# AdaLN transformer block: sparse and block attention mixer, squared-ReLU feed-forward

A Trainium2 kernel in Tile, and a series of changes to it. Each change is traced through the code, then its result is given.

The kernel modulates 256 normalised tokens of width 2048, runs two attention mixers and a feed-forward layer, and adds gated residuals. A `Stream` lists units, each with at most a load into a `raw` tile, a prep, mostly on VectorE or ScalarE, and a main that issues the matmuls, so loads and preps run ahead of mains. Modulation vectors are formed by accumulating rows of `w_ada` scaled by columns of `csil` in a tile of 128 partitions, whose partitions are summed in `reduce()`. Most weights and activations are split into a float32r high part and a remainder, and three products per pair accumulate in PSUM, with five banks under tag `mm` and three under `sd`. The framework's dependency tracking orders every read behind the writes traced before it, and slots of one tag are handed out in the order of first writes.

## The inputs

The reference program's inputs, by name, type and shape:

~~~text
x: float32 [1, 256, 2048]
c: float32 [1, 2048]
w_ada: float32 [1, 2048, 12288]
b_ada: float32 [1, 12288]
pre_norm_mix: float32 [1, 2048]
post_norm_mix: float32 [1, 2048]
w_in: float32 [1, 2048, 5656]
cmp_k_pos: float32 [1, 32, 128]
cmp_k_w1: float32 [1, 4096, 128]
cmp_k_w2: float32 [1, 128, 128]
cmp_v_pos: float32 [1, 32, 128]
cmp_v_w1: float32 [1, 4096, 128]
cmp_v_w2: float32 [1, 128, 128]
w_o: float32 [1, 2048, 2048]
pre_norm_ffn: float32 [1, 2048]
post_norm_ffn: float32 [1, 2048]
w_up: float32 [1, 2048, 8192]
w_down: float32 [1, 8192, 2048]
~~~

## The kernel

This version passes the check below. Parts that the changes do not touch are left out, as marked.

~~~python
from contextlib import ExitStack
import numpy as np
import concourse.bacc as _bacc
import concourse.bass as bass
import concourse.tile as tile
from concourse import mybir
from concourse._compat import with_exitstack
from concourse.bass_utils import run_bass_kernel_spmd as _run
from concourse.masks import make_identity
F32 = mybir.dt.float32
F32R = mybir.dt.float32r
BF16 = mybir.dt.bfloat16
AF = mybir.ActivationFunctionType
ALU = mybir.AluOpType
AX = mybir.AxisListType
P = 128
T = 256
NT = T // P
D = 2048
KD = D // P
FF = 4 * D
KF = FF // P
HD = 128
NH = 8
NG = 2
HPG = NH // NG
EPS = 1e-6
NEG = -1e30
CLEN = 32
CSTR = 16
NCMP = 16
QSCALE = HD ** -0.5
ROPE_THETA = 10000.0
KC0 = NH * HD
KW0 = KC0 + 4 * NG * HD
GW = 3 * NH
WIDE = 2 * NG * HD + GW
MB0 = KW0 + WIDE
IN_COLS = MB0 + 3 * NH * HD
M_MODS = (2, 4, 4, 4, 2)
M_PLAIN = 2
M_DIRECT = (3, 7, 11)
F_MODS = (4, 4, 4, 4)
F_GROUPS = ((0, 4), (4, 8), (8, 12), (12, 16))
F_FIRST = 1
F_AT = (0, 1, 2)
GATE_K = 54
DOWN_SPARE = (61, 63)
MM_BANKS = 5
RAWBUFS = 5
WBUFS = 5
AHEAD = 4
class Unit:
    def __init__(self, load=None, prep=None, main=None, w=0, free=None):
        self.load, self.prep, self.main, self.w, self.free = load, prep, main, w, free
        self.rel = w
class Stream:
    def __init__(self):
        self.units = []
        self.side = []
        self.rate = 1
    def add(self, units):
        self.units.extend(units)
    def step(self, n=None):
        n = self.rate if n is None else n
        while self.side and n:
            try:
                next(self.side[0])
                n -= 1
            except StopIteration:
                self.side.pop(0)
    def drain(self):
        while self.side:
            self.step(1)
    def attend(self, gen, rate):
        self.side.append(gen)
        self.rate = rate
    def run(self):
        us = self.units
        nl = npr = raws = held = 0
        for j, u in enumerate(us):
# ... lines 82 to 104 left out
            raws -= u.free == "main"
def spread(base, extra, first, last):
    out = list(base[:first])
    n = len(extra)
    at = [first + (i * (last - first)) // max(n, 1) for i in range(n)]
    i = 0
    for j in range(first, len(base) + 1):
        while i < n and at[i] <= j:
            out.extend(extra[i])
            i += 1
        if j < len(base):
            out.append(base[j])
    while i < n:
        out.extend(extra[i])
        i += 1
    return out
@with_exitstack
def tile_adaln_block(ctx: ExitStack, tc: tile.TileContext, x, c, w_ada, b_ada, g_pm, g_qm, w_in,
# ... lines 123 to 126 left out
    cp = ctx.enter_context(tc.tile_pool(name="cp", bufs=1))
    accp = ctx.enter_context(tc.tile_pool(name="accp", bufs=16))
    stp = ctx.enter_context(tc.tile_pool(name="stp", bufs=16))
    wp = ctx.enter_context(tc.tile_pool(name="wp", bufs=WBUFS))
    gp = ctx.enter_context(tc.tile_pool(name="gp", bufs=1))
    sm = ctx.enter_context(tc.tile_pool(name="sm", bufs=2))
    psp = ctx.enter_context(tc.tile_pool(name="psp", bufs=1, space=bass.MemoryType.PSUM))
    def chunk(name):
        return accp.tile([P, NT, 512], F32, tag="acc", name=name)
    def bank(name):
        return psp.tile([P, 512], F32, tag="sd", bufs=8 - MM_BANKS, name=name)
    def mbank(name):
        return psp.tile([P, 512], F32, tag="mm", bufs=MM_BANKS, name=name)
    def pair(name, dt=F32):
        return stp.tile([P, 2, T], dt, tag="st", name=name)
    def rawtile(name):
        return wp.tile([P, 2048], F32, tag="raw", bufs=RAWBUFS, name=name)
    def sigmoid_parts(dst, src):
        nc.vector.tensor_scalar(dst, src, -87.0, None, ALU.max)
        nc.scalar.activation(dst, dst, AF.Exp, scale=-1.0)
        nc.vector.tensor_scalar(dst, dst, 1.0, None, ALU.add)
    ident = cp.tile([P, P], F32, name="ident")
    make_identity(nc, ident)
    mhalf = cp.tile([P, 1], F32, name="mhalf")
    nc.gpsimd.memset(mhalf, -0.5)
    one = cp.tile([P, 1], F32, name="one")
    nc.gpsimd.memset(one, 1.0)
    cola = cp.tile([P, P], F32, name="cola")
    colb = cp.tile([P, 64], F32, name="colb")
    csil = cp.tile([P, KD], F32, name="csil")
    stagea = accp.tile([P, P], F32, tag="acc", name="stagea")
    stageb = accp.tile([64, P], F32, tag="acc", name="stageb")
    stagec = accp.tile([16, P], F32, tag="acc", name="stagec")
    nc.scalar.dma_start(stagec, c.rearrange("b (r p) -> (b r) p", p=P))
    nc.scalar.dma_start(stagea[0:96, :], b_ada.rearrange("b (r p) -> (b r) p", p=P))
    nc.scalar.dma_start(stagea[96:112, :], g_pm.rearrange("b (r p) -> (b r) p", p=P))
    nc.scalar.dma_start(stagea[112:128, :], g_pf.rearrange("b (r p) -> (b r) p", p=P))
    with tc.high_priority():
        pc = bank("pconst0")
        nc.tensor.transpose(pc[:, 0:16], stagec, ident[0:16, 0:16])
        sigmoid_parts(csil, pc[:, 0:KD])
        nc.vector.reciprocal(csil, csil)
        nc.vector.tensor_mul(csil, csil, pc[:, 0:KD])
    def columns():
        pa = bank("pconst2")
        nc.tensor.transpose(pa[:, 0:P], stagea, ident)
        nc.vector.tensor_copy(cola, pa[:, 0:P])
        for i in (1, 4):
            scale = cola[:, i * KD:(i + 1) * KD]
            nc.vector.tensor_scalar(scale, scale, 1.0, None, ALU.add)
    onesr = cp.tile([P, P], F32R, name="onesr")
    identb = cp.tile([P, P], BF16, name="identb")
    sel4 = cp.tile([P, 32], F32, name="sel4")
    mask = cp.tile([P, NT, NCMP + T], BF16, name="mask")
    rp = cp.tile([P, NT, 2, HD], F32, name="rp")
    w2 = cp.tile([P, 2, HD], F32, name="w2")
    def mask_constants():
        maskf = accp.tile([P, NT, NCMP + T], F32, tag="acc", name="maskf")
        nc.gpsimd.memset(maskf, 0.0)
        for t in range(NT):
            nc.gpsimd.affine_select(
                out=maskf[:, t, 0:NCMP], in_=maskf[:, t, 0:NCMP], compare_op=ALU.is_ge, fill=NEG,
                base=t * P - (CLEN - 1), pattern=[[-CSTR, NCMP]], channel_multiplier=1)
            nc.gpsimd.affine_select(
                out=maskf[:, t, NCMP:], in_=maskf[:, t, NCMP:], compare_op=ALU.is_ge, fill=NEG,
                base=t * P, pattern=[[-1, T]], channel_multiplier=1)
        nc.scalar.copy(mask, maskf)
    def late_constants():
        nc.sync.dma_start(rp, rope)
        nc.sync.dma_start(w2[:, 0, :], ck_w2[0])
        nc.sync.dma_start(w2[:, 1, :], cv_w2[0])
        nc.sync.dma_start(stageb[0:32, :], ck_pos[0])
        nc.sync.dma_start(stageb[32:64, :], cv_pos[0])
        nc.scalar.activation(onesr, ident, AF.Identity, bias=1.0, scale=0.0)
        nc.scalar.copy(identb, ident)
        mask_constants()
# ... lines 203 to 210 left out
    def rstd_of(name, parts):
        r = sm.tile([P, 1], F32, tag="rstd", bufs=4, name=name)
        if parts.shape[1] > 1:
            nc.vector.tensor_reduce(r, parts, axis=AX.X, op=ALU.add)
            src = r
        else:
            src = parts
        nc.vector.tensor_scalar(r, src, 1.0 / D, EPS, ALU.mult, ALU.add)
        nc.gpsimd.tensor_tensor(r, r, mhalf, ALU.pow)
        return r
    def transposed(name, src, xt, t):
        for q in range(4):
            b = bank(f"{name}_{q}")
            for i in range(4):
                k = 4 * q + i
                nc.tensor.transpose(b[:, i * P:(i + 1) * P], src(k), ident)
            for j in range(2):
                nc.scalar.copy(xt[2 * q + j][:, :, t * P:(t + 1) * P],
                               b[:, j * 256:(j + 1) * 256].rearrange("p (k q) -> p k q", k=2))
    def gemv_units(name, c0, width, both, krows, acc, first, direct=None):
        units = []
        nj = 2 if both else 1
        for i in range(KD // krows):
            st = {}
            def load(i=i, st=st):
                st["raw"] = rawtile(f"{name}{i}")
                src = w_ada[i * krows * P:(i + 1) * krows * P, c0:c0 + nj * D].rearrange(
                    "(k p) (j c) -> p k j c", p=P, j=nj)[:, :, :, 0:width]
                v = st["raw"][:, 0:krows * nj * width].rearrange(
                    "p (k j c) -> p k j c", k=krows, j=nj)
                for kk in range(krows):
                    nc.sync.dma_start(v[:, kk], src[:, kk])
            def prep(i=i, st=st):
                n = nj * width
                if i == 0:
                    first()
                for kk in range(krows):
                    k = i * krows + kk
                    w = st["raw"][:, kk * n:(kk + 1) * n]
                    if direct is not None and k in M_DIRECT:
                        direct(k, w)
                        continue
                    if k == 0 and not acc.seeded:
                        nc.vector.tensor_scalar(acc.t, w, csil[:, 0:1], None, ALU.mult)
                        continue
                    step = n // (2 if acc.seeded else 1)
                    for j in range(0, n, step):
                        part = acc.t[:, j:j + step]
                        nc.vector.scalar_tensor_tensor(part, w[:, j:j + step], csil[:, k:k + 1],
                                                       part, ALU.mult, ALU.add)
            units.append(Unit(load, prep, None, free="prep"))
        return units
    class Acc:
        def __init__(self, seeded):
            self.seeded, self.t = seeded, None
    def mod_units(tag, k0, nk, xt, stat):
        name = f"mod{tag}{k0}"
        acc = Acc(False)
        base = 0 if tag == "m" else 3 * D
        b0, g0 = (0, 6 * KD) if tag == "m" else (3 * KD, 7 * KD)
        gcol = cola[:, g0:g0 + KD]
        bias = cola[:, b0:b0 + 2 * KD].rearrange("p (s k) -> p s k", s=2)
        W = nk * P
        def first():
            if tag == "f" and k0 == 0:
                acc.t = chunk(name).rearrange("p a b -> p (a b)")[:, 0:2 * W]
            else:
                acc.t = gp.tile([P, 2 * W], F32, tag="ga", name=name)
        ks = slice(k0, k0 + nk)
        sums = {}
        def column_sums(w, v, stop):
            if "b" not in sums:
                sums["b"] = bank(f"{name}t")
                nc.tensor.matmul(sums["b"][:, 0:2 * nk].rearrange("p (s k) -> p s k", s=2), ident,
                                 bias[:, :, ks], start=True, stop=False, skip_group_check=True)
            for i in range(2 * nk):
                nc.tensor.matmul(sums["b"][:, i:i + 1], w[:, i * P:(i + 1) * P], v,
                                 start=False, stop=stop, skip_group_check=True)
        def direct(k, w):
            column_sums(w, csil[:, k:k + 1], False)
        units = gemv_units(name, base + k0 * P, W, True, min(1024 // W, 4), acc, first,
                           direct if tag == "m" and k0 == 0 else None)
        def reduce():
            red = sm.tile([P, 2 * nk], F32, tag="red", bufs=3, name=f"{name}red")
            if tag == "f" or k0:
                with tc.high_priority():
                    for i0 in range(0, 2 * nk, 4):
                        n = min(4, 2 * nk - i0)
                        b = bank(f"{name}t{i0}")
                        for i in range(n):
                            nc.tensor.transpose(b[:, i * P:(i + 1) * P],
                                                acc.t[:, (i0 + i) * P:(i0 + i + 1) * P], ident)
                        nc.vector.tensor_reduce(red[:, i0:i0 + n],
                                                b[:, 0:n * P].rearrange("p (k q) -> p k q", k=n),
                                                axis=AX.X, op=ALU.add)
                    nc.vector.tensor_add(red.rearrange("p (s k) -> p s k", s=2),
                                         red.rearrange("p (s k) -> p s k", s=2), bias[:, :, ks])
                    nc.vector.tensor_mul(red[:, nk:], red[:, nk:], gcol[:, ks])
                return lambda k: (red[:, k - k0:k - k0 + 1], red[:, nk + k - k0:nk + k - k0 + 1])
            with tc.high_priority():
                column_sums(acc.t, one, True)
                b = sums["b"]
                nc.vector.tensor_mul(red[:, nk:], b[:, nk:2 * nk], gcol[:, ks])
                nc.vector.tensor_copy(red[:, 0:nk], b[:, 0:nk])
            return lambda k: (red[:, k - k0:k - k0 + 1], red[:, nk + k - k0:nk + k - k0 + 1])
        def main():
            of = reduce()
            with tc.high_priority():
                for k in range(k0, k0 + nk):
                    xv = xt[k // 2]
                    if tag == "m" and k0 == 0 and k % 2:
                        shift, scale = of(k)
                        nc.vector.tensor_scalar(xv[:, k % 2, :], xv[:, k % 2, :], scale, shift,
                                                ALU.mult, ALU.add)
                    else:
                        modulate(xv[:, k % 2, :], xv[:, k % 2, :], *of(k))
                    if k % 2 and not (tag == "m" and k < M_PLAIN):
                        stat[k // 2] = (pair(f"{name}hi{k}", F32R), pair(f"{name}lo{k}", F32R))
                        split2(xv, *stat[k // 2])
        last = Unit(None, None, main)
        last.reduce = reduce
        units.append(last)
        return [[u] for u in units]
    def modulate(dst, src, shift, scale):
        nc.scalar.activation(dst, src, AF.Identity, bias=shift, scale=scale)
    def split2(src, hi, lo):
        nc.scalar.copy(hi, src)
        nc.vector.tensor_sub(lo, src, hi.bitcast(F32))
    def gate_units(tag, gpost, hold, whole=True):
        name = f"gate{tag}"
        acc = Acc(True)
        base = 2 * D if tag == "m" else 5 * D
        def first():
            acc.t = gp.tile([P, D], F32, tag="ga", name=name)
            nc.gpsimd.memset(acc.t, 0.0)
            nc.sync.dma_start(acc.t[0:1, :], b_ada[:, base:base + D])
        units = gemv_units(name, base, D, False, 1, acc, first)
        st = {}
        def load():
            st["raw"] = rawtile(f"{name}post")
            nc.sync.dma_start(st["raw"], gpost.partition_broadcast(P))
        def part(q):
            b = bank(f"{name}b{q}")
            qs = slice(q * 512, (q + 1) * 512)
            hi, lo = (pair(f"{name}{n}{q}", F32R).rearrange("p a b -> p (a b)") for n in ("hi", "lo"))
            split2(acc.t[:, qs], hi, lo)
            nc.tensor.matmul(b, onesr, hi, start=True, stop=False)
            nc.tensor.matmul(b, onesr, lo, start=False, stop=True)
            nc.vector.tensor_mul(acc.t[:, qs], b, st["raw"][:, qs])
            hold["G"] = acc.t
        def main():
            for q in range(4):
                part(q)
        hold["part"] = part
        if whole:
            units.append(Unit(load, None, main, free="main"))
        else:
            units.append(Unit(load))
        return [[u] for u in units]
    def weight_units(name, wap, ks, col0, parts, stat, ps_of, done, spare=(), plain=0):
        ncol = parts[-1][0] + parts[-1][1]
        units = []
        for i0 in range(0, len(ks), 2):
            st = {}
            def load(i0=i0, st=st):
                st["raw"] = rawtile(f"{name}_{ks[i0]}")
                k = ks[i0]
                nc.sync.dma_start(
                    st["raw"][:, 0:2 * ncol].rearrange("p (k c) -> p k c", k=2),
                    wap[k * P:(k + 2) * P, col0:col0 + ncol].rearrange("(k p) c -> p k c", p=P))
            for kk in range(2):
                def prep(st=st, kk=kk, i0=i0):
                    hi, lo = split(st["raw"][:, kk * ncol:(kk + 1) * ncol], f"{name}_{ks[i0] + kk}",
                                   i0 + kk in spare)
                    st[kk] = (hi, lo)
                def half(t, st=st, kk=kk, i=i0 + kk):
# ... lines 387 to 403 left out
                    stream.step()
                def main(half=half):
                    for t in range(NT):
                        half(t)
# ... lines 408 to 414 left out
    def token_major(us, between=None, parts=1):
        halves = [u.half for u in us]
        def main():
            for t in range(NT):
                if t and parts > 1:
                    for n in range(parts):
                        for h in halves:
                            h(t, (n,))
                else:
                    for h in halves:
                        h(t)
                if between is not None:
                    between(t)
        for u in us[:-1]:
            u.main, u.rel = None, 0
        us[-1].main, us[-1].rel = main, sum(u.w for u in us)
    def split(src, name, spare=False):
        n = src.shape[1]
        pool, tags = (accp, ("acc", "acc")) if spare else (wp, ("whi", "wlo"))
        hi = pool.tile([P, 1024], F32R, tag=tags[0], name=f"{name}hi")
        lo = pool.tile([P, 1024], F32R, tag=tags[1], name=f"{name}lo")
        nc.scalar.copy(hi[:, 0:n], src)
        nc.vector.tensor_sub(lo[:, 0:n], src, hi[:, 0:n].bitcast(F32))
        return hi, lo
    def products(o, shi, slo, whi, wlo, first, last):
        nc.tensor.matmul(o, shi, whi, start=first, stop=False)
        nc.tensor.matmul(o, shi, wlo, start=False, stop=False)
        nc.tensor.matmul(o, slo, whi, start=False, stop=last)
    def banks(name):
        ps = {}
        def of(ci, t, first):
            if first:
                ps[ci, t] = mbank(f"{name}_{ci}_{t}")
            return ps[ci, t]
        return of
    xnm = []
    def x_units(t):
        st = {}
        def load():
            st["x"] = [chunk(f"x{t}{h}").rearrange("p a b -> p (a b)") for h in range(2)]
            with tc.high_priority():
                for h, v in enumerate(st["x"]):
                    nc.sync.dma_start(v, x[t * P:(t + 1) * P, h * 1024:(h + 1) * 1024])
        def prep():
            junk = gp.tile([P, D], F32, tag="ga", name=f"xj{t}")
            ss = sm.tile([P, 2], F32, tag="ss", name=f"xss{t}")
            for h, v in enumerate(st["x"]):
                nc.scalar.activation(junk[:, h * 1024:(h + 1) * 1024], v, AF.Square,
                                     accum_out=ss[:, h:h + 1])
            with tc.high_priority():
                r = rstd_of(f"xr{t}", ss)
                for v in st["x"]:
                    nc.vector.tensor_scalar(v, v, r, None, ALU.mult)
        def main():
            if t == 0:
                xnm.extend(pair(f"xnm{i}") for i in range(KD // 2))
            transposed(f"xt{t}", lambda k: st["x"][k // 8][:, (k % 8) * P:(k % 8 + 1) * P], xnm, t)
        u = Unit(None, prep, main)
        u.begin = load
        return u
    hstat = {}
    def hs(k, t):
        if k < M_PLAIN:
            return xnm[k // 2][:, k % 2, t * P:(t + 1) * P]
        hi, lo = hstat[k // 2]
        return hi[:, k % 2, t * P:(t + 1) * P], lo[:, k % 2, t * P:(t + 1) * P]
    mixctx = ctx.enter_context(ExitStack())
    mixp = mixctx.enter_context(tc.tile_pool(name="mixp", bufs=1))
    wide = mixp.tile([P, NT, WIDE], F32, name="wide")
    C2 = [(0, 512), (512, 512)]
    acc = {}
    blocks = {
        "kv": (KC0, C2, ("kcv", "ksv")),
        "kw": (KW0, [(0, WIDE // 2), (WIDE // 2, WIDE // 2)], None),
        "qn": (0, C2, ("qn0", "qn1")),
        "qm": (MB0, C2, ("qm0", "qm1")),
        "km": (MB0 + NH * HD, C2, ("km0", "km1")),
        "vm": (MB0 + 2 * NH * HD, C2, ("vm0", "vm1")),
    }
    begun = set()
    def in_done(name, dsts, parts):
        def done(ci, t, b):
            off, wd = parts[ci]
            if dsts is None:
                dst = wide[:, t, off:off + wd]
            else:
                n = dsts[ci]
                if n not in acc:
                    acc[n] = chunk(n)
                dst = acc[n][:, t, :]
            if (name, ci, t) not in begun:
                begun.add((name, ci, t))
                nc.scalar.copy(dst, b[:, 0:wd])
            else:
                nc.vector.tensor_add(dst, b[:, 0:wd], dst)
        return done
    kt = mixp.tile([P, NG, NCMP + 2 * T], F32, name="kt")
    vcn = mixp.tile([NCMP, NG, HD], F32, name="vcn")
    gates = mixp.tile([P, NT, GW], F32, name="gates")
    scmp = mixp.tile([P, HPG, NT, NCMP], F32, name="scmp")
    ot = {}
    def roped(dst, src, nh, t):
        tmp = accp.tile([P, 4, HD], F32, tag="acc", name="rtmp")
        cs = rp[:, t, 0, :].unsqueeze(1).to_broadcast([P, nh, HD])
        nc.vector.tensor_mul(dst, src, cs)
        h2 = HD // 2
        sw = tmp[:, 0:nh, :]
        for a in range(2):
            sn = rp[:, t, 1, a * h2:(a + 1) * h2].unsqueeze(1).to_broadcast([P, nh, h2])
            nc.vector.tensor_mul(sw[:, :, a * h2:(a + 1) * h2],
                                 src[:, :, (1 - a) * h2:(2 - a) * h2], sn)
        nc.vector.tensor_add(dst, dst, sw)
    def head_transposes(name, src, dst, scale=None):
        for hp in range(2):
            b = bank(f"{name}{hp}")
# ... lines 530 to 538 left out
    def four(ap):
        return ap.rearrange("p (h d) -> p h d", d=HD)
    def rope4(name, src):
        dst = chunk(name)
        for t in range(NT):
            roped(four(dst[:, t, :]), four(src[:, t, :]), 4, t)
        return dst
    xl = {}
    def cmp_inputs():
# ... lines 548 to 550 left out
        for which, src, off, pos in (("k", kr, 0, posk), ("v", acc["kcv"], NG * HD, posv)):
            ext = accp.tile([P, NG, T + CSTR], F32, tag="acc", name=f"cext{which}")
# ... lines 553 to 560 left out
            xs = accp.tile([P, CLEN, NG, NCMP], F32, tag="acc", name=f"xl{which}")
# ... lines 562 to 568 left out
    cps = {}
    def cmp_units(which, w1):
        units = []
        for half in range(2):
            st = {}
            def load(half=half, st=st):
                st["raw"] = rawtile(f"w1{which}{half}")
                nc.sync.dma_start(
                    st["raw"].rearrange("p (l h) -> p l h", h=HD),
                    w1[half * 2048:(half + 1) * 2048, :].rearrange("(l p) h -> p l h", p=P))
            def main(half=half, st=st):
                if half == 0:
                    cps[which] = bank(f"cps{which}")
                b = cps[which]
                for i in range(16):
                    l = half * 16 + i
                    j = l % 4
                    nc.tensor.matmul(b[32 * j:32 * j + 32, 0:HD],
                                     xl[which][:, l, :, :].rearrange("p g c -> p (g c)"),
                                     st["raw"][:, i * HD:(i + 1) * HD],
                                     start=l < 4, stop=l >= CLEN - 4, skip_group_check=True)
                if half == 1:
                    cmp_finish(which)
            units.append(Unit(load, None, main, free="main"))
        return units
    def cmp_finish(which):
        part = mixp.tile([P, HD], F32, tag="cpart", bufs=1, name=f"cpart{which}")
# ... lines 596 to 598 left out
        sh = mixp.tile([P, 32], F32, tag="csh", bufs=1, name=f"csh{which}")
# ... lines 600 to 628 left out
    def scores(b, t, o, q, keyt, lo, n, msk):
        nc.tensor.matmul(b[:, o:o + n], q, keyt, start=True, stop=False)
        nc.tensor.matmul(b[:, o + lo:o + n], identb, msk, start=False, stop=True)
    def softmax(b, spans, e, es, sums):
        nm = mixp.tile([P, 2], F32, tag="nm", bufs=4, name="nm")
        for i, (o, n) in enumerate(spans):
            nc.vector.tensor_reduce(nm[:, i:i + 1], b[:, o:o + n], axis=AX.X, op=ALU.max,
                                    negate=True)
        for i, (o, n) in enumerate(spans):
            nc.scalar.activation(e[:, es[i]:es[i] + n], b[:, o:o + n], AF.Exp,
                                 bias=nm[:, i:i + 1], accum_out=sums[:, i:i + 1])
    def pt_transposes(name, e, dst):
        b = bank(name)
        for i in range(3):
            nc.tensor.transpose(b[:, i * P:(i + 1) * P],
                                e[:, (0, 128, 256)[i]:(128, 256, 384)[i]], ident)
        nc.scalar.copy(dst, b[:, 0:384])
    def out_split(b, h):
        if h % 2 == 0:
            ot[h // 2] = (pair(f"othi{h}", F32R), pair(f"otlo{h}", F32R))
        hi, lo = ot[h // 2]
        nc.scalar.copy(hi[:, h % 2, :], b[:, 0:T])
        nc.vector.tensor_sub(lo[:, h % 2, :], b[:, 0:T], hi[:, h % 2, :].bitcast(F32))
    def pv(b, vs, pt, first, last):
        nc.tensor.matmul(b[:, 0:T], vs[0], pt[:, 0:T], start=first, stop=False)
        nc.tensor.matmul(b[:, P:T], vs[1], pt[:, T:T + P], start=False, stop=last)
    def nsa():
        qt, ee, pts, ss = {}, {}, {}, {}
        def q_part(g):
            r = rope4(f"qr{g}", acc[f"qn{g}"])
            yield
            qt[g] = accp.tile([P, HPG, T], F32, tag="acc", name=f"qt{g}")
            head_transposes(f"qt{g}", r, qt[g], QSCALE)
            yield
        def s_part(h):
            g, i = divmod(h, HPG)
            q = [qt[g][:, i, t * P:(t + 1) * P] for t in range(NT)]
            e = mixp.tile([P, 2, 384], F32, tag="ee", bufs=2, name=f"ee{h}")
            sums = mixp.tile([P, 2, NT], F32, tag="sums", bufs=3, name=f"sums{h}")
# ... lines 668 to 681 left out
        def t_part(h):
# ... lines 683 to 690 left out
            pt = accp.tile([P, 2, 384], F32, tag="acc", name=f"pt{h}")
# ... lines 692 to 696 left out
        def c_part(g):
            s8 = scmp.rearrange("p h t c -> p (h t) c")
            m = mixp.tile([P, HPG * NT], F32, tag="cm", bufs=1, name=f"cm{g}")
            w = mixp.tile([P, HPG, NT], F32, tag="cw", bufs=1, name=f"cw{g}")
# ... lines 701 to 712 left out
            pc = accp.tile([NCMP, HPG, T], F32, tag="acc", name=f"pc{g}")
# ... lines 714 to 748 left out
    def moba():
        qt, km, ee, pts, ss = {}, {}, {}, {}, {}
        def qk_part(g):
            r = rope4(f"mq{g}", acc[f"qm{g}"])
            yield
            qt[g] = accp.tile([P, HPG, T], F32, tag="acc", name=f"mqt{g}")
            head_transposes(f"mqt{g}", r, qt[g], QSCALE)
            yield
            r = rope4(f"mk{g}", acc[f"km{g}"])
            yield
            km[g] = accp.tile([P, HPG, T], F32, tag="acc", name=f"mkt{g}")
            head_transposes(f"mkt{g}", r, km[g])
            yield
        def s_part(h):
            g, i = divmod(h, HPG)
            e = mixp.tile([P, 384], F32, tag="ee", bufs=2, name=f"me{h}")
            sums = mixp.tile([P, NT], F32, tag="sums", bufs=3, name=f"ms{h}")
            b = bank(f"sm{h}")
            scores(b, 0, 0, qt[g][:, i, 0:P], km[g][:, i, 0:P], 0, P, mask[:, 0, NCMP:NCMP + P])
            scores(b, 1, P, qt[g][:, i, P:T], km[g][:, i, :], P, T, mask[:, 0, NCMP:NCMP + P])
            softmax(b, [(0, P), (P, T)], e, (0, P), sums)
            ee[h], ss[h] = e, sums
            yield
        def t_part(h):
            e, sums = ee.pop(h), ss.pop(h)
            nc.vector.reciprocal(sums, sums)
            for t in range(NT):
                es = slice(t * P, (t + 1) * P + t * P)
                nc.scalar.mul(e[:, es], e[:, es], sums[:, t:t + 1])
            pt = accp.tile([P, 384], F32, tag="acc", name=f"mp{h}")
            pt_transposes(f"mpt{h}", e, pt)
            pts[h] = pt
            yield
        def o_part(h):
            g, i = divmod(h, HPG)
            b = bank(f"om{h}")
            pv(b, [acc[f"vm{g}"][:, t, i * HD:(i + 1) * HD] for t in range(NT)], pts.pop(h),
               True, True)
            out_split(b, NH + h)
            yield
        yield from qk_part(0)
        for h in range(NH):
            yield from s_part(h)
            if h >= 1:
                yield from t_part(h - 1)
            if h == 1:
                yield from qk_part(1)
            if h >= 2:
                yield from o_part(h - 2)
        yield from t_part(NH - 1)
        yield from o_part(NH - 2)
        yield from o_part(NH - 1)
    gate_m, gate_f = {}, {}
    k0s = np.cumsum((0,) + M_MODS).tolist()
    mods = [mod_units("m", k0, n, xnm, hstat) for k0, n in zip(k0s, M_MODS)]
    xu = [x_units(0), x_units(1)]
    columns()
    gm = gate_units("m", g_qm, gate_m)
    def call(f):
        return [Unit(None, None, f)]
    def in_units(name, k0, k1):
        c0, parts, dsts = blocks[name]
        return weight_units(f"in_{name}{k0}", w_in, list(range(k0, k1)), c0, parts, hs,
                            banks(f"in_{name}{k0}"), in_done(name, dsts, parts), plain=M_PLAIN)
    def flat(lists):
        return [u for b in lists for u in b]
    turn0 = in_units("qm", 0, 6)
    turn1 = in_units("kv", 2, 10)
    turn2 = in_units("qm", 6, 14)
    m0 = flat(mods[0])
    load0 = m0[0].load
    def load_first():
        load0()
        for u in xu:
            u.begin()
    m0[0].load = load_first
    stream.add(xu + m0)
    base = flat(in_units(n, 0, 2) for n in ("kv", "kw", "qn", "vm", "km")) + turn0[:2]
    stream.add(spread(base, mods[1], 1, len(base) - 1))
    base = turn0[2:] + flat(in_units(n, 2, 6) for n in ("km", "vm", "qn", "kw")) + turn1[:4]
    base.insert(3, Unit(None, late_constants))
    stream.add(spread(base, mods[2], 0, len(base) - 3))
    base = turn1[4:] + flat(in_units(n, 6, 10) for n in ("kw", "qn", "vm", "km")) + turn2[:4]
    stream.add(spread(base, mods[3], 0, len(base) - 3))
    base = turn2[4:]
    per = [in_units(n, 10, 16) for n in ("kv", "kw", "qn")]
    stream.add(spread(base, mods[4], 0, len(base) - 1))
    w1 = cmp_units("k", ck_w1[0]) + cmp_units("v", cv_w1[0])
    base = per[0] + per[1] + call(cmp_inputs) + call(keys)
    base += spread(per[2], [[u] for u in w1], 2, len(per[2]))
    base += (call(lambda: stream.attend(nsa(), 2)) + in_units("qm", 14, 16)
             + in_units("km", 10, 16) + in_units("vm", 10, 16))
    stream.add(spread(base, gm[:3], len(base) - 8, len(base)))
    def os_(k, t):
        hi, lo = ot[k // 2]
        return hi[:, k % 2, t * P:(t + 1) * P], lo[:, k % 2, t * P:(t + 1) * P]
    oacc = {}
    osq = [sm.tile([P, 4], F32, name=f"osq{t}", bufs=1) for t in range(NT)]
    def o_done(half, grp):
        def done(ci, t, b):
            n = half * 2 + ci
            if n not in oacc:
                oacc[n] = chunk(f"oacc{n}")
            dst = oacc[n][:, t, :]
# ... lines 853 to 859 left out
    def o_units(grp):
        ks = list(range(grp * NH, (grp + 1) * NH))
        res = []
        for half in range(2):
            name = f"wo{grp}{half}"
            res += weight_units(name, w_o, ks, half * 1024, C2, os_, banks(name),
                                o_done(half, grp),
                                (1, 3, 5) if half and grp else ())
        return res
    xs = {}
    def xagain(t):
        def load():
            xs[t] = rawtile(f"xa{t}")
            nc.sync.dma_start(xs[t], x[t * P:(t + 1) * P, :])
        return Unit(load, None, None)
# ... lines 875 to 877 left out
    def fs(k, t):
        hi, lo = fstat[k // 2]
        return hi[:, k % 2, t * P:(t + 1) * P], lo[:, k % 2, t * P:(t + 1) * P]
    x2h = {"mod": {}}
    def keep_mod(k0, n, last):
        def main():
            f = last.reduce()
            x2h["mod"].update((k, f(k)) for k in range(k0, k0 + n))
        return [Unit(None, None, main)]
    first_mods = [g for k0, n, m in zip(k0s, F_MODS, ffn_mods[:F_FIRST])
                  for g in m[:-1] + [keep_mod(k0, n, m[-1][0])]]
    def open_x2():
        mixctx.close()
        x2p = ctx.enter_context(tc.tile_pool(name="x2p", bufs=1))
        x2h["x"] = x2p.tile([P, NT, D], F32, name="x2")
    def after_mixer(t):
# ... lines 894 to 900 left out
        with tc.high_priority():
            r = rstd_of(f"or{t}", osq[t])
            ss = sm.tile([P, 4], F32, tag="ss4", name=f"x2ss{t}")
            for n in range(4):
                cs = slice(n * 512, (n + 1) * 512)
                nc.vector.scalar_tensor_tensor(x2[:, t, cs], oacc[n][:, t, :], r, xs[t][:, cs],
                                               ALU.mult, ALU.add)
                nc.scalar.activation(xs[t][:, cs], x2[:, t, cs], AF.Square,
                                     accum_out=ss[:, n:n + 1])
            r2 = rstd_of(f"x2r{t}", ss)
            for q in range(4):
                cs = slice(q * 512, (q + 1) * 512)
                if q % 2:
                    nc.scalar.mul(xs[t][:, cs], x2[:, t, cs], r2)
                else:
                    nc.vector.tensor_scalar(xs[t][:, cs], x2[:, t, cs], r2, None, ALU.mult)
                b = bank(f"x2t{t}{q}")
                for i in range(4):
                    k = 4 * q + i
                    nc.tensor.transpose(b[:, i * P:(i + 1) * P], xs[t][:, k * P:(k + 1) * P],
                                        ident)
                ts_ = slice(t * P, (t + 1) * P)
                for j in range(2):
# ... lines 924 to 930 left out
                    for i in range(2):
                        modulate(xm[:, i, :], bv[:, i, :], *x2h["mod"][k + i])
                    hi, lo = fstat[k // 2]
                    split2(xm, hi[:, :, ts_], lo[:, :, ts_])
    o0, o1 = o_units(0), o_units(1)
    stream.add(call(stream.drain))
    extra = gm[3:] + first_mods
    stream.add(spread(call(lambda: stream.attend(moba(), 1)) + o0, extra[:17], 2, len(o0)))
    stream.add(call(stream.drain))
    token_major(o1[-8:], after_mixer)
    o1 = (spread(o1[:-8], extra[17:], 0, len(o1) - 12)
          + call(open_x2) + o1[-8:-3] + [xagain(0), xagain(1)] + o1[-3:])
    stream.add(o1 + [Unit(free="main"), Unit(free="main")])
    NB = FF // 1024
    facc = {}
    later = []
    def squares(n):
        f = facc[n]
        bs = []
        for j in range(2):
            b = bank(f"ft{n}{j}")
            for i in range(2):
                for t in range(NT):
                    nc.tensor.transpose(b[:, (2 * i + t) * P:(2 * i + t + 1) * P],
                                        f[:, t, (2 * j + i) * P:(2 * j + i + 1) * P], ident)
            bs.append(b)
        fv = f.rearrange("p a b -> p (a b)")
        for j in range(2):
            nc.scalar.activation(fv[:, j * 512:(j + 1) * 512], bs[j], AF.Square)
    def up_done(blk, g):
        def done(ci, t, b):
            n = blk * 2 + ci
            if n not in facc:
                facc[n] = chunk(f"facc{n}")
            dst = facc[n][:, t, :]
            if g == 0:
                nc.scalar.copy(dst, b)
            else:
                nc.vector.tensor_add(dst, b, dst)
            if g == len(F_GROUPS) - 1:
                nc.scalar.activation(dst, dst, AF.Relu)
                if t == NT - 1:
                    later.append(n)
        return done
    def later_unit():
        if later:
            squares(later.pop(0))
    gf = gate_units("f", g_qf, gate_f, False)
    for g, span in enumerate(F_GROUPS):
# ... lines 980 to 995 left out
        at = len(base) - 6
        stream.add(spread(base[:at], extra[:-1], start, at) + flat(extra[-1:])
                   + base[at:])
    fst, dps = {}, {}
    def fsplit(q):
        hi, lo = pair(f"fhi{q}", F32R), pair(f"flo{q}", F32R)
        f = facc[q // 2].rearrange("p a b -> p (a b)").rearrange("p (k q) -> p k q", k=4)
        f = f[:, 2 * (q % 2):2 * (q % 2) + 2, :]
        nc.scalar.copy(hi, f)
        nc.vector.tensor_sub(lo, f, hi.bitcast(F32))
        fst[q] = (hi, lo)
    fsq = [sm.tile([P, 4], F32, name=f"fsq{t}", bufs=1) for t in range(NT)]
    fg = {}
    def ends(k, n, t):
        q = k - GATE_K
        cut = n == t == 0
        return k == 0 or cut and 0 <= q < 4, k == KF - 1 or cut and 0 <= q + 1 < 4
    def part_done(q):
        if q == 0:
            fg[0] = chunk("fg0")
            nc.scalar.copy(fg[0][:, 0, :], dps[0, 0])
        else:
            nc.vector.tensor_add(fg[0][:, 0, :], dps[0, 0], fg[0][:, 0, :])
    def down_done(n, t, b):
        if n not in fg:
            fg[n] = chunk(f"fg{n}")
        if n == t == 0:
            b = fg[0][:, 0, :]
            nc.vector.tensor_add(b, dps[0, 0], b)
        junk = pair("junk").rearrange("p a b -> p (a b)")
        nc.scalar.activation(junk, b, AF.Square, accum_out=fsq[t][:, n:n + 1])
        nc.vector.tensor_mul(fg[n][:, t, :], b, gate_f["G"][:, n * 512:(n + 1) * 512])
    def finish(t):
        x2 = x2h["x"]
        with tc.high_priority():
            r = rstd_of(f"fr{t}", fsq[t])
        for n in range(4):
            cs = slice(n * 512, (n + 1) * 512)
            nc.vector.scalar_tensor_tensor(x2[:, t, cs], fg[n][:, t, :], r, x2[:, t, cs],
                                           ALU.mult, ALU.add)
            if t:
                nc.sync.dma_start(out[t * P:(t + 1) * P, cs], x2[:, t, cs])
        if t == 0:
            nc.sync.dma_start(out[0:P, :], x2[:, 0, :])
    def down_units(k):
        st = {}
        def load():
            st["raw"] = rawtile(f"dn{k}")
            nc.sync.dma_start(st["raw"], w_down[k * P:(k + 1) * P, :])
        def prep():
            if k % 2 == 0:
                fsplit(k // 2)
            st["w"] = [split(st["raw"][:, i * 1024:(i + 1) * 1024], f"dn{k}{i}",
                             k in DOWN_SPARE) for i in range(2)]
        def main():
            if k == 0:
                for t in range(NT):
                    for n in range(4):
                        own = (n, t) in ((0, 0), (3, 1), (2, 1))
                        dps[n, t] = (bank if own else mbank)(f"dps{n}{t}")
            q = k - GATE_K
            if 0 <= q < 4:
                half(1)
                gate_f["part"](q)
                dps[0, 0] = bank(f"dps00_{q}")
                half(0, (1, 2, 3, 0))
            else:
                half(0)
            if 0 <= q + 1 < 4:
                part_done(q + 1)
            if not 0 <= q < 4:
                half(1)
        def half(t, order=(0, 1, 2, 3)):
            hi, lo = fst[k // 2]
            ts_ = slice(t * P, (t + 1) * P)
            for n in order:
                whi, wlo = st["w"][n // 2]
                cs = slice((n % 2) * 512, (n % 2 + 1) * 512)
                products(dps[n, t], hi[:, k % 2, ts_], lo[:, k % 2, ts_], whi[:, cs],
                         wlo[:, cs], *ends(k, n, t))
                if k == KF - 1:
                    down_done(n, t, dps[n, t])
# ... lines 1078 to 1086 left out
def kernel(**inputs):
# ... lines 1088 to 1098 left out
    for n in names + ["rope"]:
        a = np.ascontiguousarray(tab if n == "rope" else inputs[n])
        arrays[f"in_{n}_dram"] = a
        args.append(nc.dram_tensor(f"in_{n}_dram", a.shape, mybir.dt.from_np(a.dtype),
                                   kind="ExternalInput").ap())
    args.append(nc.dram_tensor("out_0_dram", (1, T, D), F32, kind="ExternalOutput").ap())
# ... lines 1105 to 1109 left out
~~~

## The check

Each version is built for the chip and then run in the instruction-level simulator with its race detector on. The run must end, and the outputs must be finite and agree with the reference within bounds. A version can fail by a data race (a PSUM bank conflict among them), a semaphore race, a deadlock, NaN or inf, wrong values, a read of memory that it has not written, or a refusal by the build. The simulator fills memory that was never written with NaN and refuses most reads of bytes that still belong to an earlier tile. Tile gives a tile its slot at its first write; tiles of one tag take their slots in the order in which the code first writes them, while other ready work may be reordered; a deadlock over slots is found when the kernel is built.

## Change 1, to the kernel above

~~~diff
--- before.py
+++ after.py
@@ -292,7 +292,7 @@
                            direct if tag == "m" and k0 == 0 else None)
         def reduce():
             red = sm.tile([P, 2 * nk], F32, tag="red", bufs=3, name=f"{name}red")
-            if tag == "f" or k0:
+            if tag == "f" and k0:
                 with tc.high_priority():
                     for i0 in range(0, 2 * nk, 4):
                         n = min(4, 2 * nk - i0)
~~~

In `reduce()`, the branch condition becomes `tag == "f" and k0`, so later "m" groups and the first "f" group take the `column_sums` path instead of transposes and `tensor_reduce`. Two things are to be checked: whether `column_sums` adds bias and all of `acc.t` exactly once within the `sums["b"]` bank, and whether `red` holds the same shift and scale columns that the callers of `reduce()` expect.

The identity matmul on `bias[:, :, ks]` is issued once, under `if "b" not in sums`, with `start=True` over columns `0:2 * nk` and all 128 partitions. The Trainium skill's page "PSUM — Partial Sum Buffer" says that such a matmul clears the bank's written bits, overwrites and sets them on its columns, and that a matmul without the flag adds where the bit is set. So every `start=False` matmul adds to the bias.

Only the "m" group at `k0 == 0` has a `direct`: k = 3, 7 and 11 go to the bank and the other 13 rows to `acc.t`. In every other group `acc.t` holds all 16. `column_sums(acc.t, one, True)` then adds each of the `2 * nk` blocks of 128 columns once, so nothing is lost or doubled.

The load lays `acc.t` out as shift blocks, then scale blocks, and `bias` is ordered the same way, with `columns()` having added 1 to the scale. `red[:, 0:nk]` receives the shift and `red[:, nk:]` the scale times `gcol[:, ks]`. The lambda returns exactly those two columns, in the order `modulate` takes them.

Verdict: it passes the check.

Result: the version passed the check.

## Change 2, on top of change 1

~~~diff
--- before.py
+++ after.py
@@ -37,9 +37,9 @@
 WIDE = 2 * NG * HD + GW
 MB0 = KW0 + WIDE
 IN_COLS = MB0 + 3 * NH * HD
-M_MODS = (2, 4, 4, 4, 2)
+M_MODS = (2, 2, 4, 4, 4)
 M_PLAIN = 2
-M_DIRECT = (3, 7, 11)
+M_DIRECT = (3, 7, 11, 13, 15)
 F_MODS = (4, 4, 4, 4)
 F_GROUPS = ((0, 4), (4, 8), (8, 12), (12, 16))
 F_FIRST = 1
@@ -461,17 +461,15 @@
             for h, v in enumerate(st["x"]):
                 nc.scalar.activation(junk[:, h * 1024:(h + 1) * 1024], v, AF.Square,
                                      accum_out=ss[:, h:h + 1])
-            with tc.high_priority():
-                r = rstd_of(f"xr{t}", ss)
-                for v in st["x"]:
-                    nc.vector.tensor_scalar(v, v, r, None, ALU.mult)
+            r = rstd_of(f"xr{t}", ss)
+            for v in st["x"]:
+                nc.vector.tensor_scalar(v, v, r, None, ALU.mult)
         def main():
             if t == 0:
                 xnm.extend(pair(f"xnm{i}") for i in range(KD // 2))
             transposed(f"xt{t}", lambda k: st["x"][k // 8][:, (k % 8) * P:(k % 8 + 1) * P], xnm, t)
-        u = Unit(None, prep, main)
-        u.begin = load
-        return u
+        load()
+        return Unit(None, prep, main)
     hstat = {}
     def hs(k, t):
         if k < M_PLAIN:
@@ -803,6 +801,7 @@
     mods = [mod_units("m", k0, n, xnm, hstat) for k0, n in zip(k0s, M_MODS)]
     xu = [x_units(0), x_units(1)]
     columns()
+    stream.add(xu)
     gm = gate_units("m", g_qm, gate_m)
     def call(f):
         return [Unit(None, None, f)]
@@ -812,33 +811,27 @@
                             banks(f"in_{name}{k0}"), in_done(name, dsts, parts), plain=M_PLAIN)
     def flat(lists):
         return [u for b in lists for u in b]
-    turn0 = in_units("qm", 0, 6)
-    turn1 = in_units("kv", 2, 10)
-    turn2 = in_units("qm", 6, 14)
-    m0 = flat(mods[0])
-    load0 = m0[0].load
-    def load_first():
-        load0()
-        for u in xu:
-            u.begin()
-    m0[0].load = load_first
-    stream.add(xu + m0)
+    turn0 = in_units("qm", 0, 4)
+    turn1 = in_units("kv", 2, 8)
+    turn2 = in_units("qm", 4, 12)
+    stream.add(flat(mods[0]))
     base = flat(in_units(n, 0, 2) for n in ("kv", "kw", "qn", "vm", "km")) + turn0[:2]
-    stream.add(spread(base, mods[1], 1, len(base) - 1))
-    base = turn0[2:] + flat(in_units(n, 2, 6) for n in ("km", "vm", "qn", "kw")) + turn1[:4]
+    stream.add(spread(base, mods[1], 3, len(base) - 1))
+    base = turn0[2:] + flat(in_units(n, 2, 4) for n in ("km", "vm", "qn", "kw")) + turn1[:2]
     base.insert(3, Unit(None, late_constants))
-    stream.add(spread(base, mods[2], 0, len(base) - 3))
-    base = turn1[4:] + flat(in_units(n, 6, 10) for n in ("kw", "qn", "vm", "km")) + turn2[:4]
-    stream.add(spread(base, mods[3], 0, len(base) - 3))
-    base = turn2[4:]
-    per = [in_units(n, 10, 16) for n in ("kv", "kw", "qn")]
-    stream.add(spread(base, mods[4], 0, len(base) - 1))
+    stream.add(spread(base, mods[2], 0, len(base) - 2))
+    base = turn1[2:] + flat(in_units(n, 4, 8) for n in ("kw", "qn", "vm", "km")) + turn2[:4]
+    stream.add(spread(base, mods[3], 0, len(base) - 5))
+    base = turn2[4:] + in_units("km", 8, 12)
+    per = [in_units(n, 8, 16) for n in ("kv", "kw", "qn")]
+    stream.add(spread(base, mods[4][:-1], 0, len(base)))
+    stream.add(mods[4][-1])
     w1 = cmp_units("k", ck_w1[0]) + cmp_units("v", cv_w1[0])
     base = per[0] + per[1] + call(cmp_inputs) + call(keys)
-    base += spread(per[2], [[u] for u in w1], 2, len(per[2]))
-    base += (call(lambda: stream.attend(nsa(), 2)) + in_units("qm", 14, 16)
-             + in_units("km", 10, 16) + in_units("vm", 10, 16))
-    stream.add(spread(base, gm[:3], len(base) - 8, len(base)))
+    base += spread(per[2], [[u] for u in w1], 3, len(per[2]))
+    base += (call(lambda: stream.attend(nsa(), 2)) + in_units("qm", 12, 16)
+             + in_units("km", 12, 16) + in_units("vm", 8, 16))
+    stream.add(spread(base, gm[:5], 4, len(base)))
     def os_(k, t):
         hi, lo = ot[k // 2]
         return hi[:, k % 2, t * P:(t + 1) * P], lo[:, k % 2, t * P:(t + 1) * P]
@@ -934,11 +927,11 @@
                     split2(xm, hi[:, :, ts_], lo[:, :, ts_])
     o0, o1 = o_units(0), o_units(1)
     stream.add(call(stream.drain))
-    extra = gm[3:] + first_mods
-    stream.add(spread(call(lambda: stream.attend(moba(), 1)) + o0, extra[:17], 2, len(o0)))
+    extra = gm[5:] + first_mods
+    stream.add(spread(call(lambda: stream.attend(moba(), 1)) + o0, extra[:15], 2, len(o0)))
     stream.add(call(stream.drain))
     token_major(o1[-8:], after_mixer)
-    o1 = (spread(o1[:-8], extra[17:], 0, len(o1) - 12)
+    o1 = (spread(o1[:-8], extra[15:], 0, len(o1) - 12)
           + call(open_x2) + o1[-8:-3] + [xagain(0), xagain(1)] + o1[-3:])
     stream.add(o1 + [Unit(free="main"), Unit(free="main")])
     NB = FF // 1024
~~~

The change regroups the "m" modulation columns, extends `M_DIRECT`, issues the x loads when `x_units` is called, and reorders the projection units. Two things are to be checked: whether each `hs(k, t)` operand is modulated and, where needed, split before any `in_units` matmul uses it, and whether the `acc` and `ga` tiles can all get slots in the new first-write order.

`M_MODS` gives offsets 0, 2, 4, 8 and 12, all even, so each pair `stat[k // 2]` is made within one group. `flat(mods[0])` precedes all units of k 0 and 1, which `hs` serves from `xnm` unsplit. The five lists of `mods[1]` land at positions 3, 4, 6, 7 and 9 of 12, before the list with k 2 and 3. `mods[2]` ends at 9 of 13, before k 4 to 7; `mods[3]` ends at 16 of 24, before k 8 to 11. `stream.add(mods[4][-1])` precedes every unit of k 12 to 15. Each operand is therefore written before a matmul uses it. The rows k = 13 and 15 added to `M_DIRECT` move from `acc.t` to the bank, and k = 0 still seeds `acc.t`.

In `acc`, `stagec`, `stagea` and four x chunks are 6 tiles, and ten projection chunks make 16, the number of slots. `stageb` and `maskf` bring the count to 18, so two releases are needed; the first six are freed by transposes that need no later `acc` tile.

In `ga`, `xj0`, `xj1`, five accumulators and `gatem` follow one another. Each accumulator's last reader is its own `column_sums`, which needs no later `ga` tile, so the chain closes no circle.

Verdict: it passes the check.

Result: the version passed the check.

## Change 3, on top of change 2

~~~diff
--- before.py
+++ after.py
@@ -271,8 +271,9 @@
         gcol = cola[:, g0:g0 + KD]
         bias = cola[:, b0:b0 + 2 * KD].rearrange("p (s k) -> p s k", s=2)
         W = nk * P
+        early = tag == "m" and k0 < M_PLAIN
         def first():
-            if tag == "f" and k0 == 0:
+            if early or tag == "f" and k0 == 0:
                 acc.t = chunk(name).rearrange("p a b -> p (a b)")[:, 0:2 * W]
             else:
                 acc.t = gp.tile([P, 2 * W], F32, tag="ga", name=name)
~~~

The accumulator of "m" groups with `k0 < M_PLAIN` moves from the single `ga` slot of `gp` to an `accp` chunk. Two things are to be checked: whether the `acc` tag has a slot free for this chunk at its first write, without a circular wait, and whether the remaining `ga` tiles still follow one another with each released before the next is written.

The offsets are 0, 2, 4, 8 and 12, so `k0 < M_PLAIN` holds for one group only. First writes in `acc` run: `stagec` and `stagea` by DMA, then `x00`, `x01`, `x10` and `x11` when `x_units` calls `load()`, then this chunk, where the product of k = 0 is written. It is the seventh tile of 16 slots and waits for no release. The chunk has 1024 columns and the view takes `2 * W` = 512.

Ten projection chunks, `stageb` and `maskf` bring the count to 19, so three releases are needed. `stagec` is free once it is transposed into `pc`, `stagea` once `columns()` has transposed it, and the x chunks after `transposed`. None of those readers needs an `acc` tile written later, so no wait turns back on itself.

What stays in `ga` up to the mixer's gate is `xj0`, `xj1`, the accumulators at k0 = 2, 4, 8 and 12, then `gatem`; the tiles after it are untouched. Each junk tile ends with its two `AF.Square` activations. Each accumulator ends with `column_sums(acc.t, one, True)`, which reads only that tile, `one`, `ident` and the bias. The single slot passes along in order.

Verdict: it passes the check.

Result: the version passed the check.

## Change 4, on top of change 2

~~~diff
--- before.py
+++ after.py
@@ -164,9 +164,14 @@
     with tc.high_priority():
         pc = bank("pconst0")
         nc.tensor.transpose(pc[:, 0:16], stagec, ident[0:16, 0:16])
-        sigmoid_parts(csil, pc[:, 0:KD])
-        nc.vector.reciprocal(csil, csil)
-        nc.vector.tensor_mul(csil, csil, pc[:, 0:KD])
+        sig = gp.tile([P, KD], F32, tag="ga", name="csig")
+        sigmoid_parts(sig, pc[:, 0:KD])
+        nc.vector.reciprocal(sig, sig)
+        nc.vector.tensor_mul(csil, sig, pc[:, 0:KD])
+    def load_columns():
+        nc.sync.dma_start(stagea[0:96, :], b_ada.rearrange("b (r p) -> (b r) p", p=P))
+        nc.sync.dma_start(stagea[96:112, :], g_pm.rearrange("b (r p) -> (b r) p", p=P))
+        nc.sync.dma_start(stagea[112:128, :], g_pf.rearrange("b (r p) -> (b r) p", p=P))
     def columns():
         pa = bank("pconst2")
         nc.tensor.transpose(pa[:, 0:P], stagea, ident)
@@ -271,8 +276,9 @@
         gcol = cola[:, g0:g0 + KD]
         bias = cola[:, b0:b0 + 2 * KD].rearrange("p (s k) -> p s k", s=2)
         W = nk * P
+        early = tag == "m" and k0 < M_PLAIN
         def first():
-            if tag == "f" and k0 == 0:
+            if early or tag == "f" and k0 == 0:
                 acc.t = chunk(name).rearrange("p a b -> p (a b)")[:, 0:2 * W]
             else:
                 acc.t = gp.tile([P, 2 * W], F32, tag="ga", name=name)
~~~

The sigmoid of c is computed in a `ga` tile, `csig`, before `csil` is written; `load_columns` is defined, and early "m" accumulators move to `accp` chunks. Two things are to be checked: whether `csig` releases the one `ga` slot before the x junk tile is written, and whether the `acc` tag can give the early accumulator a slot at its first write.

`csig` is the first tile of tag `ga`, which has one slot. It is written by the `ALU.max` step from `pc`, then rewritten by the exponential, the added 1 and the reciprocal. Its last reader is `nc.vector.tensor_mul(csil, sig, pc[:, 0:KD])`. This chain needs `stagec`, `ident` and one `sd` bank, and no other `ga` tile. `xj0` is first written in the prep of `x_units(0)`, which comes later in the code, so it takes the slot after that multiply. Nothing before the multiply waits for `xj0`, and the wait has one direction.

The first writes of `acc` are `stagec`, `stagea`, the four x chunks, and then the accumulator of the group at `k0` = 0. That is 7 tiles against 16 slots, so the accumulator waits for no release. It is freed by its own `column_sums`, which needs no later `acc` tile. Its first product reads `csil[:, 0:1]`, which the multiply above writes.

`load_columns` is defined but called nowhere. The three `nc.scalar.dma_start` lines still fill rows 0 to 95, 96 to 111 and 112 to 127 of `stagea` before `columns()` transposes it, so `cola` is complete.

Verdict: it passes the check.

Result: the version passed the check.
